# A change to a kernel

A Trainium2 kernel in raw Bass. Each change is traced through the code before it is run; then its result is given, and at the end why.

## The inputs

From the reference program:

~~~python
D_MODEL = 1024
BATCH = 1
SEQ = 256
DEPTH = 1
HEAD_DIM = 64
N_FOX_HEADS = D_MODEL // 128
N_DIFF_HEADS = D_MODEL // 256
DIFF_V_DIM = 2 * HEAD_DIM
FOX_WIDTH = N_FOX_HEADS * HEAD_DIM
DIFF_QK_WIDTH = N_DIFF_HEADS * 2 * HEAD_DIM
DIFF_WIDTH = N_DIFF_HEADS * DIFF_V_DIM
MIX_WIDTH = FOX_WIDTH + DIFF_WIDTH
FOX_Q0 = 0
FOX_K0 = FOX_Q0 + FOX_WIDTH
FOX_V0 = FOX_K0 + FOX_WIDTH
FOX_F0 = FOX_V0 + FOX_WIDTH
DIFF_Q0 = FOX_F0 + N_FOX_HEADS
DIFF_K0 = DIFF_Q0 + DIFF_QK_WIDTH
DIFF_V0 = DIFF_K0 + DIFF_QK_WIDTH
IN_WIDTH = DIFF_V0 + DIFF_WIDTH
BLOCK_Q = 128
NUM_BUCKETS = 32
MAX_DISTANCE = 128
N_EXPERTS = 32
TOP_K = 4
D_FF = D_MODEL
SWIGLU_ALPHA = 1.702
SWIGLU_LIMIT = 7.0
MOE_BLOCK = 256
PLE_DIM = 256
NORM_EPS = 1e-6
NEG_INF = -1e30
kernel_name = 'hybrid_fox_diffattn_moe_ple'
_drawn_inputs = setup_inputs
def setup_inputs(seed: int = 0) -> dict:
    key = jax.random.key(seed)
    ks = jax.random.split(key, 26)
    f32 = jnp.float32
    nrm = lambda k, shape, s: jax.random.normal(k, shape, f32) * s
    gain = lambda k, shape: 1.0 + 0.02 * jax.random.normal(k, shape, f32)
    return {
        'x': nrm(ks[0], (BATCH, SEQ, D_MODEL), 1.0),
        'p': nrm(ks[1], (DEPTH, BATCH, SEQ, PLE_DIM), 1.0),
        'rel_bias': nrm(ks[2], (NUM_BUCKETS, N_DIFF_HEADS), 0.3),
        'g_attn': gain(ks[3], (DEPTH, D_MODEL)),
        'w_in': nrm(ks[4], (DEPTH, D_MODEL, IN_WIDTH), D_MODEL ** -0.5),
        'b_f': 3.0 + 0.5 * jax.random.normal(ks[5], (DEPTH, N_FOX_HEADS), f32),
        'g_fox_q': gain(ks[6], (DEPTH, HEAD_DIM)),
        'g_fox_k': gain(ks[7], (DEPTH, HEAD_DIM)),
        'g_diff_q': gain(ks[8], (DEPTH, HEAD_DIM)),
        'g_diff_k': gain(ks[9], (DEPTH, HEAD_DIM)),
        'lambda_q1': nrm(ks[10], (DEPTH, HEAD_DIM), 0.1),
        'lambda_k1': nrm(ks[11], (DEPTH, HEAD_DIM), 0.1),
        'lambda_q2': nrm(ks[12], (DEPTH, HEAD_DIM), 0.1),
        'lambda_k2': nrm(ks[13], (DEPTH, HEAD_DIM), 0.1),
        'g_subln': gain(ks[14], (DEPTH, DIFF_V_DIM)),
        'w_out': nrm(ks[15], (DEPTH, MIX_WIDTH, D_MODEL), MIX_WIDTH ** -0.5),
        'g_mlp': gain(ks[16], (DEPTH, D_MODEL)),
        'w_router': nrm(ks[17], (DEPTH, D_MODEL, N_EXPERTS), D_MODEL ** -0.5),
        'b_router': nrm(ks[18], (DEPTH, N_EXPERTS), 0.01),
        'w1': nrm(ks[19], (DEPTH, N_EXPERTS, D_MODEL, 2 * D_FF), D_MODEL ** -0.5),
        'b1': nrm(ks[20], (DEPTH, N_EXPERTS, 2 * D_FF), 0.01),
        'w2': nrm(ks[21], (DEPTH, N_EXPERTS, D_FF, D_MODEL), D_FF ** -0.5),
        'b2': nrm(ks[22], (DEPTH, N_EXPERTS, D_MODEL), 0.01),
        'g_ple': gain(ks[23], (DEPTH, D_MODEL)),
        'w_ple_gate': nrm(ks[24], (DEPTH, D_MODEL, D_MODEL), D_MODEL ** -0.5),
        'w_ple_proj': nrm(ks[25], (DEPTH, PLE_DIM, D_MODEL), PLE_DIM ** -0.5),
    }
def setup_inputs(seed=0):
    import zlib
    import numpy as np
    out = dict(_drawn_inputs(seed))
    spreads = {}
    factors = {'g_fox_q': 5.014,
     'g_fox_k': 5.149,
     'lambda_q1': 6.816,
     'g_subln': 2.746,
     'b1': 8.0,
     'b2': 8.0,
     'g_ple': 200.0,
     'b_router': 2.892}
    for name, (base, spread) in spreads.items():
        noise = np.random.default_rng([zlib.crc32(name.encode()), seed]).standard_normal(out[name].shape)
        drawn = base * np.exp(spread * noise) if base else spread * noise
        out[name] = __import__('jax').numpy.asarray(drawn.astype(out[name].dtype))
    for name, factor in factors.items():
        out[name] = (out[name] * factor).astype(out[name].dtype)
    return out
~~~

## The kernel

This version passes the check below. Parts that the changes do not touch are left out, as marked.

~~~python
import numpy as np
import concourse.bass as bass
from concourse import mybir
from concourse.alu_op_type import AluOpType as ALU
from contextlib import ExitStack
F32 = mybir.dt.float32
I32 = mybir.dt.int32
U32 = mybir.dt.uint32
ACT = mybir.ActivationFunctionType
X = mybir.AxisListType.X
P = 128
T = 256
TT = T // P
D = 1024
KD = D // P
FOX_HEADS, DIFF_HEADS, HD, DV = 8, 4, 64, 128
AUG = HD + 2
FOX_F0 = 3 * FOX_HEADS * HD
GROUP = 512
GROUP_COL = [0, 512, 1024, FOX_F0 + 8, FOX_F0 + 520, FOX_F0 + 1032]
UNITS = 12
QK_UNITS = [0, 1, 2, 3, 6, 7, 8, 9]
V_UNITS = [4, 5, 10, 11]
EPS = 1e-6
NEG = -1e30
LAM_INIT = 0.8 - 0.6 * 1.0
ALPHA, LIMIT = 1.702, 7.0
BUCKETS, VROW = 32, 384
E = 32
TOPK = 4
SLOTS = 64
MORE = T // SLOTS - 1
EXTRA = T * TOPK // SLOTS
ITEMS = E + EXTRA
COLS = ITEMS + 2
RING = 12
CH = 2048
EARLY = 5
ORDER = ([("proj", 0), ("cum", 0)]
         + [s for u in range(1, 5) for s in (("proj", u), ("qkT", u - 1))]
         + [("proj", 5), ("sc", 0), ("sc", 1)]
         + [("proj", 6), ("pt", 0), ("pt", 1), ("sc", 2), ("sc", 3)]
         + [("proj", 7), ("qkT", 6), ("pv", 0), ("pv", 1), ("pt", 2), ("pt", 3), ("sc", 4), ("sc", 5)]
         + [("proj", 8), ("qkT", 7), ("pv", 2), ("pv", 3), ("pt", 4), ("pt", 5), ("sc", 6), ("sc", 7)]
# ... lines 45 to 50 left out
def spread(ap, axis, n):
    dims = [list(d) for d in ap.ap]
    dims.insert(axis, [0, n])
    return bass.AP(ap.tensor, ap.offset, dims)
class Turns:
    def __init__(self, eng, sem):
        self.eng, self.sem, self.n, self.base = eng, sem, 0, 0
    def step(self, ins):
        ins.then_inc(self.sem, 1)
        self.n += 1
    def link(self, ins):
        self.step(ins)
        self.eng.wait_ge(self.sem, self.base + self.n)
def build(nc, a, out):
    with ExitStack() as ctx:
        def sb(name, shape, dt=F32):
            return ctx.enter_context(nc.sbuf_tensor(name, shape, dt))
        def sem(name):
            return ctx.enter_context(nc.semaphore(name))
        ring = sb("ring", [P, RING, CH])
        wide = sb("wide", [P, KD, D])
        hres = sb("hres", [P, TT, D])
        xn = sb("xn", [P, TT, D])
        aT = sb("aT", [P, KD, T])
        junk = aT[:, :, :].rearrange("p k t -> p (k t)").rearrange("p (h n) -> p h n", h=TT)
# ... lines 76 to 88 left out
        ssq, rstd, mhalf = cut(TT), cut(TT), cut(8)
# ... lines 90 to 120 left out
        S = [at(10528, VROW), at(10912, VROW), at(0, VROW), at(VROW, VROW)]
        PT = [at(11296, VROW), at(11680, VROW)]
        sq = at(12064, GROUP)
        b1r, b2r = at(1056, 2 * D), at(3104, D)
        pin, pT = at(3104, TT, 256), at(3616, TT, T)
        hT = at(0, 4, P)
        o = [4128]
        def take(*shape):
            v = at(o[0], *shape)
            o[0] += int(np.prod(shape))
            return v
        wp = take(TT, D)
# ... lines 133 to 140 left out
        M = take(TT, E)
# ... lines 142 to 146 left out
        mid_junk = at(5152, TT, D)
        bcol = at(672, 1)
        lT = at(712, T)
        halfsum = dms
# ... lines 151 to 153 left out
        Y = [ctx.enter_context(nc.psum_tensor(f"sum{i}", [P, 512], F32)) for i in range(4)]
        H = ctx.enter_context(nc.psum_tensor("hidden", [P, 1024], F32))
        GB = ctx.enter_context(nc.psum_tensor("tokens", [P, 512], F32))
        TB = ctx.enter_context(nc.psum_tensor("outputs", [P, 512], F32))
        B = Y + [H[:, 0:512], H[:, 512:1024], GB, TB]
        skew = nc.dram_tensor("skew", (P, DIFF_HEADS * VROW), F32, kind="Internal").ap()
        names = """consts_made mhalf_made gain_ones gain_scaled masked_bucket vec_loaded head_loaded wf_loaded router_loaded
            gcols_T gcols_ready vrow_T vrow_ready skew_stored t5_loaded
            sums_ready mean_ready pow_done xn_ready xT_done xT_ready
            fT_done fT_copied f_done z_ready fe_ready logf_ready cum_done c_ready lam_ready lam_exp
            proj_done sq_ready qk_scaled v_copied qk_ready turned turned_copied
            sc_done sc_masked sc_max exp_done comb_ready pt_done pt_copied pv_done pv_taken dsum_ready
            mixT_done mixT_copied wout_loaded out_done res_ready
            logitsT_done lT_ready logits_done top_ready mask_ready gate_exp ranks_done ranks_taken extra_ready byexpert_T byexpert_ready offs_done
            items_ready tables_done tables_ready iotas_made b_loaded b_used
            b1_cleared gt_cleared chunk_used sel_ready sg_ready expert_ready gath_done gath_taken glu_ready sig_ready
            hid_ready hT_done hT_taken out_taken sgt_done sgt_taken comb_done
            gate_loaded tail_loaded y_taken pT_done pT_ready pp_done gate_done sigmoid_ready gated y_final stored
            dve_turn act_turn pool_turn""".split()
        s = {n: sem(n) for n in names}
        x_loaded = [sem(f"x_loaded{i}") for i in range(TT)]
        win_loaded = [sem(f"win_loaded{i}") for i in range(RING)]
        chunk_loaded = [sem(f"chunk_loaded{i}") for i in range(RING)]
        w_in = a["w_in"][0]
        w1, w2 = a["w1"][0], a["w2"][0]
        def rows(ap):
            return ap.rearrange("(k p) n -> p k n", p=P)
        def unit_free(eng, u):
            if u in QK_UNITS:
                eng.wait_ge(s["qk_scaled"], QK_UNITS.index(u) + 1)
            else:
                eng.wait_ge(s["v_copied"], V_UNITS.index(u) + 1)
        turned_after, n_turned = {}, 0
        for step, i in ORDER:
# ... lines 188 to 194 left out
        def buf(i):
            return i % 2 if i < 8 else i % 4
        def first_buf(job):
            return job % 2 if job < 8 else 2 * (job % 2)
        def first_sum(job):
            return job % 2 if job < 8 else 2 * (job - 8)
        TRB = B[4:6]
        early = [wide[:, 2 * c:2 * c + 2, :].rearrange("p k n -> p (k n)") for c in range(4)]
        early.append(aT[:, :, :].rearrange("p k t -> p (k t)"))
        block = ctx.enter_context(nc.Block())
        @block.sync
        def _(sp):
            x, pe_in = a["x"][0], a["p"][0, 0]
            for tt in range(TT):
                sp.dma_start(hres[:, tt, :], x[tt * P:(tt + 1) * P, :]).then_inc(x_loaded[tt], 16)
            for c in range(RING):
                g, half = c // 2, c % 2
                if c == 0:
                    sp.wait_ge(s["vec_loaded"], 16 * 5)
                if c == 2:
                    sp.wait_ge(s["wf_loaded"], 16 * 2)
                    sp.wait_ge(s["head_loaded"], 16 * 11)
                src = rows(w_in[half * 512:(half + 1) * 512, GROUP_COL[g]:GROUP_COL[g] + GROUP])
                sp.dma_start(ring[:, c, :].rearrange("p (k n) -> p k n", k=4), src).then_inc(win_loaded[c], 16)
            sp.dma_start(wide[:, :, :], rows(a["w_out"][0])).then_inc(s["wout_loaded"], 16)
            def load(e, c, dst):
                if c < KD:
# ... lines 222 to 226 left out
            def load_item(e, before, chunks=range(RING)):
                for c in chunks:
                    before(c)
                    load(e, c, ring[:, c, :])
# ... lines 231 to 242 left out
            sp.dma_start(wp, rows(a["w_ple_proj"][0])).then_inc(s["tail_loaded"], 16)
            sp.dma_start(pin, pe_in.rearrange("(t p) n -> p t n", p=P)).then_inc(s["tail_loaded"], 16)
            for c in range(EARLY):
                sp.wait_ge(chunk_loaded[c], 32)
                sp.wait_ge(s["chunk_used"], c + 1)
                load(2, c, ring[:, c, :])
            load_item(1, lambda c: sp.wait_ge(s["chunk_used"], c + 1), range(EARLY, RING))
            load_item(2, lambda c: sp.wait_ge(s["chunk_used"], RING + c + 1), range(EARLY, RING))
            with sp.Fori(3, E) as e:
                load_item(e, lambda c: sp.wait_ge(s["chunk_used"], (e - 1) * RING + (c + 1)))
            sp.wait_ge(s["tables_ready"], 1)
            n = sp.value_load(ints[0:1, EXTRA:EXTRA + 1], min_val=0, max_val=EXTRA)
            with sp.If(n > 0):
                with sp.Fori(0, (n + 1) // 2 * 2) as i:
                    e = sp.value_load(ints[0:1, bass.ds(i, 1)], min_val=0, max_val=E - 1)
                    load_item(e, lambda c: sp.wait_ge(s["chunk_used"], (i + (E - 1)) * RING + (c + 1)))
            sp.wait_ge(s["chunk_used"], RING + EARLY)
            sp.dma_start(wide[:, :, :], rows(a["w_ple_gate"][0])).then_inc(s["gate_loaded"], 16)
            for q in range(4):
                tt, half = q // 2, q % 2
                sp.wait_ge(s["y_final"], q + 1)
                sp.dma_start(out[0, tt * P:(tt + 1) * P, half * 512:(half + 1) * 512],
                             xn[:, tt, half * 512:(half + 1) * 512]).then_inc(s["stored"], 16)
            sp.wait_ge(s["stored"], 64)
        @block.gpsimd
        def _(pool):
            g = nc.gpsimd
            tn = Turns(pool, s["pool_turn"])
            g.memset(mhalf, -0.5).then_inc(s["mhalf_made"], 1)
            g.memset(ident[:, :], 0.0).then_inc(s["pool_turn"], 1)
            g.memset(ones[:, :], 1.0).then_inc(s["pool_turn"], 1)
            g.memset(fmask, 0.0).then_inc(s["pool_turn"], 1)
            tn.n = 3
            pool.wait_ge(s["pool_turn"], 3)
            g.affine_select(out=ident[:, :], in_=ident[:, :], compare_op=ALU.not_equal, fill=1.0, base=0,
                            pattern=[[-1, P]], channel_multiplier=1).then_inc(s["consts_made"], 1)
            g.affine_select(out=upper[:, :], in_=ones[:, :], compare_op=ALU.is_ge, fill=0.0, base=0,
                            pattern=[[1, P]], channel_multiplier=-1).then_inc(s["consts_made"], 1)
            g.affine_select(out=fmask[:, P:T], in_=fmask[:, P:T], compare_op=ALU.is_ge, fill=NEG, base=0,
                            pattern=[[-1, P]], channel_multiplier=1).then_inc(s["consts_made"], 1)
            pows = {"norm": [(ssq[:, tt:tt + 1], rstd[:, tt:tt + 1]) for tt in range(TT)],
                    "qk": [(ms, qr)], "sub": [(dms, dr)]}
            k = 0
            def power(src, dst):
                nonlocal k
                k += 1
                pool.wait_ge(s["mean_ready"], k)
                g.tensor_tensor(dst, src, mhalf[:, 0:src.shape[1]], ALU.pow).then_inc(s["pow_done"], 1)
            for pair in pows["norm"]:
                power(*pair)
            pool.wait_ge(s["vrow_ready"], 1)
            pool.dma_start(skew[:, :].rearrange("p (h n) -> h p n", h=DIFF_HEADS),
                           spread(vrow[0:DIFF_HEADS, :], 1, P)).then_inc(s["skew_stored"], 16)
            n = DIFF_HEADS * VROW
            back = bass.AP(skew.tensor, skew.offset + P - 1, [[n - 1, P], [VROW, DIFF_HEADS], [1, T]])
            for step, i in ORDER:
                if (step, i) == ("proj", 6):
                    pool.wait_ge(s["skew_stored"], 16)
                    pool.dma_start(t5, back).then_inc(s["t5_loaded"], 16)
                if step == "proj" and i in QK_UNITS:
                    power(*pows["qk"][0])
                if step == "pv" and i >= 8:
                    power(*pows["sub"][0])
            pool.wait_ge(s["pv_done"], 12)
            pool.wait_ge(s["sc_masked"], 16)
            g.iota(iota1, [[1, SLOTS]], base=1, channel_multiplier=0,
                   allow_small_or_imprecise_dtypes=True).then_inc(s["iotas_made"], 1)
            g.iota(iotae, [[1, E]], base=0, channel_multiplier=0,
                   allow_small_or_imprecise_dtypes=True).then_inc(s["iotas_made"], 1)
            g.iota(iota16, [[1, EXTRA]], base=0, channel_multiplier=0,
                   allow_small_or_imprecise_dtypes=True).then_inc(s["iotas_made"], 1)
            g.iota(iotap, [[0, 1]], base=0, channel_multiplier=1,
                   allow_small_or_imprecise_dtypes=True).then_inc(s["iotas_made"], 1)
            g.memset(arena[:, 1056:4128], 0.0).then_inc(s["b1_cleared"], 1)
            g.memset(GT, 0.0).then_inc(s["gt_cleared"], 1)
            g.memset(outs, 0.0).then_inc(s["out_taken"], 2)
            g.memset(SGT, 0.0).then_inc(s["sgt_taken"], 1)
            for pair in pows["norm"]:
                power(*pair)
            for pair in pows["norm"]:
                power(*pair)
        @block.scalar
        def _(act):
# ... lines 326 to 334 left out
            def sums(tt, scratch):
                c.activation(scratch[:, tt, :], hres[:, tt, :], ACT.Square,
                             accum_out=ssq[:, tt:tt + 1]).then_inc(s["sums_ready"], 1)
# ... lines 338 to 356 left out
            def tr_copy(j, dst, src, scale):
                act.wait_ge(s["turned"], j + 1)
                c.activation(dst, src, ACT.Copy if isinstance(scale, float) else ACT.Identity,
                             scale=scale).then_inc(s["turned_copied"], 1)
            act.wait_ge(s["gain_scaled"], 1)
            j = 0
            for step, i in ORDER:
# ... lines 364 to 390 left out
                elif step == "pt":
                    if i >= 2:
                        act.wait_ge(s["pv_done"], i - 1)
                    tr_copy(j, PT[i % 2], TRB[j % 2][:, 0:VROW], 1.0)
                    j += 1
                elif step == "pv" and i >= 8:
                    act.wait_ge(s["pv_done"], i + 1)
                    act.wait_ge(s["pow_done"], powers_before[step, i])
                    for b in range(TT):
                        ins = c.activation(sq[:, b * DV:(b + 1) * DV], B[6 + i % 2][:, b * DV:(b + 1) * DV],
                                           ACT.Square, scale=rsum[:, first_sum(i), b:b + 1], accum_out=dms[:, b:b + 1])
                        ins.then_inc(s["dsum_ready"], 1)
                elif step == "mix":
                    for tt in range(TT):
                        tr_copy(j, aT[:, 4 * i:4 * i + 4, tt * P:(tt + 1) * P],
                                TRB[j % 2][:, :].rearrange("p (h t) -> p h t", h=4), gsub if i else 1.0)
                        j += 1
            act.dma_start(bcol[0:E, :], a["b_router"].rearrange("a p -> p a")).then_inc(s["router_loaded"], 16)
            for tt in range(TT):
                for half, dst in enumerate((halfsum, ssq)):
                    act.wait_ge(s["res_ready"], 2 * tt + half + 1)
                    cols = slice(half * 512, (half + 1) * 512)
                    c.activation(mid_junk[:, tt, cols], hres[:, tt, cols], ACT.Square,
                                 accum_out=dst[:, tt:tt + 1]).then_inc(s["sums_ready"], 1)
            for tt in range(TT):
                act.wait_ge(s["top_ready"], tt + 1)
                c.activation(e4[:, tt, :], mx8[:, tt, 0:TOPK], ACT.Exp, bias=nv0[:, tt:tt + 1],
                             accum_out=es[:, tt:tt + 1]).then_inc(s["gate_exp"], 1)
            act.wait_ge(s["tables_ready"], 1)
            n = act.value_load(ints[0:1, EXTRA:EXTRA + 1], min_val=0, max_val=EXTRA)
            with act.Fori(0, (n + 1) // 2 + E // 2) as p:
                for i in range(2):
                    act.wait_ge(s["glu_ready"], 2 * p + (i + 1))
                    c.activation(sig, glu, ACT.Sigmoid, scale=ALPHA).then_inc(s["sig_ready"], 1)
                    if i == 0:
                        act.wait_ge(s["sgt_done"], p + 1)
                        c.copy(SGT.rearrange("p a t -> p (a t)"), GB[:, :]).then_inc(s["sgt_taken"], 1)
                    act.wait_ge(s["hT_done"], 2 * p + (i + 1))
                    c.copy(hT.rearrange("p k c -> p (k c)"), TB[:, :]).then_inc(s["hT_taken"], 1)
                    act.wait_ge(s["chunk_used"], 2 * RING * p + (i + 1) * RING)
                    c.copy(outs[0:SLOTS, i, :], TB[0:SLOTS, :])
                    c.copy(outs[SLOTS:P, 1 - i, :], TB[SLOTS:P, :]).then_inc(s["out_taken"], 1)
            for tt in range(TT):
                act.wait_ge(s["y_taken"], 2 * tt + 2)
                sums(tt, junk)
            for q in range(4):
                act.wait_ge(s["gate_done"], q + 1)
                c.activation(ring[:, q, 0:512], Y[q][:, :], ACT.Sigmoid).then_inc(s["sigmoid_ready"], 1)
        @block.tensor
        def _(pe):
            mm, tr = nc.tensor.matmul, nc.tensor.transpose
            pe.wait_ge(s["consts_made"], 2)
            pe.wait_ge(s["vec_loaded"], 16 * 5)
            tr(B[0][:, 0:3 * KD], grow[0:3 * KD, :], ident[0:3 * KD, 0:3 * KD]).then_inc(s["gcols_T"], 1)
            pe.wait_ge(s["masked_bucket"], 1)
            mm(B[7][0:DIFF_HEADS, 0:VROW], relb[0:BUCKETS + 1, :], bucket[0:BUCKETS + 1, :],
               start=True, stop=True).then_inc(s["vrow_T"], 1)
            def turn_x(k, tt, banks):
                pe.wait_ge(s["xn_ready"], TT * k + tt + 1)
                for b in range(2):
                    for m in range(4):
                        ins = tr(banks[2 * tt + b][:, m * P:(m + 1) * P],
                                 xn[:, tt, (4 * b + m) * P:(4 * b + m + 1) * P], ident[:, :])
                    ins.then_inc(s["xT_done"], 1)
            for tt in range(TT):
                turn_x(0, tt, B[2:6])
# ... lines 457 to 468 left out
            def bank_turn():
                if j >= 2:
                    pe.wait_ge(s["turned_copied"], j - 1)
                return TRB[j % 2]
# ... lines 473 to 578 left out
            def turn_logits(tt):
                pe.wait_ge(s["lT_ready"], tt + 1)
                tr(B[5][:, T + tt * E:T + (tt + 1) * E], lT[0:E, tt * P:(tt + 1) * P],
                   ident[0:E, 0:E]).then_inc(s["logits_done"], 1)
# ... lines 583 to 593 left out
            turn_logits(1)
            pe.wait_ge(s["mask_ready"], 1)
            mm(B[2][:, 0:E], upper[:, :], M[:, 0, :], start=True, stop=True)
            mm(B[2][:, E:2 * E], ones[:, :], M[:, 0, :], start=True, stop=False)
            mm(B[3][0:E, 0:1], M[:, 0, :], ones[:, 0:1], start=True, stop=False)
            pe.wait_ge(s["mask_ready"], 2)
            mm(B[2][:, E:2 * E], upper[:, :], M[:, 1, :], start=False, stop=True)
            mm(B[3][0:E, 0:1], M[:, 1, :], ones[:, 0:1], start=False, stop=True).then_inc(s["ranks_done"], 1)
            def gather(b):
                for k in range(4):
                    for tt in range(TT):
                        ins = mm(GB[:, k * P:(k + 1) * P], xn[:, tt, (4 * b + k) * P:(4 * b + k + 1) * P],
                                 Sel[:, tt, :], start=(k == 0 and tt == 0), stop=(tt == 1), skip_group_check=True)
                ins.then_inc(s["gath_done"], 1)
            def combine():
                for q in range(4):
                    tt, half = q // 2, q % 2
                    ins = mm(Y[q][:, :], SGT[:, half, tt * P:(tt + 1) * P], outs[:, half, :],
                             start=False, stop=False, skip_group_check=True)
                ins.then_inc(s["comb_done"], 1)
            pe.wait_ge(s["ranks_taken"], 1)
            for q, table in enumerate((P1i, Gi)):
                for tt in range(TT):
                    ins = tr(B[4][0:E, q * T + tt * P:q * T + (tt + 1) * P], table[:, tt, 0:E], ident[:, :])
            ins.then_inc(s["byexpert_T"], 1)
            pe.wait_ge(s["extra_ready"], 1)
            mm(B[5][0:E, 0:1], upper[0:E, 0:E], extra[0:E, :], start=True, stop=True)
            mm(B[5][0:1, 1:2], ones[0:E, 0:1], extra[0:E, :], start=True, stop=True).then_inc(s["offs_done"], 1)
            pe.wait_ge(s["sel_ready"], 1)
            gather(0)
            pe.wait_ge(s["b_loaded"], 32)
            pe.wait_ge(s["byexpert_ready"], 1)
            for q in range(4):
                tt, half = q // 2, q % 2
                ins = mm(Y[q][:, :], GT[:, tt * P:(tt + 1) * P], b2r[:, half * 512:(half + 1) * 512],
                         start=True, stop=False, skip_group_check=True)
            ins.then_inc(s["b_used"], 1)
            pe.wait_ge(s["items_ready"], 1)
            w = EXTRA + 2
# ... lines 633 to 645 left out
            def pair(p, first=False):
                def chunk(c, i):
                    return early[c] if first and i == 1 and c < EARLY else ring[:, c, :]
                for i in range(2):
                    if i == 0:
                        pe.wait_ge(s["expert_ready"], p + 1)
                    for g in range(2):
                        for u in range(2):
                            c0 = u * D + g * 512
                            mm(H[u * SLOTS:(u + 1) * SLOTS, g * 512:(g + 1) * 512],
                               expert1[:, i * SLOTS:(i + 1) * SLOTS], b1r[:, c0:c0 + 512], start=True, stop=False)
                    for k in range(KD):
                        if i == 0 and k % 4 == 0:
                            pe.wait_ge(s["gath_taken"], 2 * p + (k // 4 + 1))
                        pe.wait_ge(chunk_loaded[k], (2 * p + (i + 1)) * 16)
                        for g in range(2):
                            for u in range(2):
                                c0 = u * D + g * 512
                                ins = mm(H[u * SLOTS:(u + 1) * SLOTS, g * 512:(g + 1) * 512],
                                         xsel[:, k, i * SLOTS:(i + 1) * SLOTS], chunk(k, i)[:, c0:c0 + 512],
                                         start=False, stop=(k == KD - 1))
                        ins.then_inc(s["chunk_used"], 1)
                    if i == 0:
                        pe.wait_ge(s["out_taken"], 2 * p + 2)
                        pe.wait_ge(s["sgt_taken"], p + 1)
                        combine()
                        pe.wait_ge(s["sg_ready"], p + 1)
                        for v in range(2):
                            for tt in range(TT):
                                ins = tr(GB[:, (2 * v + tt) * P:(2 * v + tt + 1) * P],
                                         SG[:, tt, v * SLOTS:v * SLOTS + P], ident[:, :])
                        ins.then_inc(s["sgt_done"], 1)
                    else:
                        pe.wait_ge(s["sel_ready"], p + 2)
                        pe.wait_ge(s["sgt_taken"], p + 2)
                        gather(0)
                    pe.wait_ge(s["hid_ready"], 2 * p + (i + 1))
                    if i:
                        pe.wait_ge(s["out_taken"], 2 * p + 3)
                    for k in range(4):
                        ins = tr(TB[:, k * P:(k + 1) * P], prod[:, k * P:(k + 1) * P], ident[:, :])
                    ins.then_inc(s["hT_done"], 1)
                    if i:
                        pe.wait_ge(s["gath_taken"], 2 * p + 3)
                        gather(1)
                    pe.wait_ge(s["hT_taken"], 2 * p + (i + 1))
                    for k in range(KD):
                        c = KD + k // 2
                        if k % 2 == 0:
                            pe.wait_ge(chunk_loaded[c], (2 * p + (i + 1)) * 16)
                        for u in range(2):
                            c0 = (k % 2) * D + (u ^ i) * 512
                            ins = mm(TB[u * SLOTS:(u + 1) * SLOTS, :],
                                     hT[:, k % 4, (k // 4) * SLOTS:(k // 4 + 1) * SLOTS], chunk(c, i)[:, c0:c0 + 512],
                                     start=(k == 0), stop=(k == KD - 1))
                        if k % 2:
                            ins.then_inc(s["chunk_used"], 1)
            pair(0, first=True)
            with pe.Fori(1, pairs) as p:
                pair(p)
            pe.wait_ge(s["tail_loaded"], 32)
            pe.wait_ge(s["gath_taken"], pairs * 2 + 2)
            for k in range(2):
                for tt in range(TT):
                    ins = tr(GB[:, k * T + tt * P:k * T + (tt + 1) * P], pin[:, tt, k * P:(k + 1) * P], ident[:, :])
            ins.then_inc(s["pT_done"], 1)
            pe.wait_ge(s["out_taken"], pairs * 2 + 2)
            pe.wait_ge(s["sgt_taken"], pairs + 1)
            combine()
            pe.wait_ge(s["pT_ready"], 1)
            for q in range(4):
                tt, half = q // 2, q % 2
                for k in range(2):
                    ins = mm(B[4 + q][:, :], pT[:, k, tt * P:(tt + 1) * P], wp[:, k, half * 512:(half + 1) * 512],
                             start=(k == 0), stop=(k == 1))
            ins.then_inc(s["pp_done"], 1)
            for tt in range(TT):
                turn_x(2, tt, Y)
            pe.wait_ge(s["gate_loaded"], 16)
            for q in range(4):
                tt, half = q // 2, q % 2
                pe.wait_ge(s["xT_ready"], 8 + max(q + 1, 2 * tt + 2))
                for k in range(KD):
                    ins = mm(Y[q][:, :], aT[:, k, tt * P:(tt + 1) * P], wide[:, k, half * 512:(half + 1) * 512],
                             start=(k == 0), stop=(k == KD - 1))
                ins.then_inc(s["gate_done"], 1)
        @block.vector
        def _(dve):
            v = nc.vector
            tn = Turns(dve, s["dve_turn"])
            v.memset(gains, 1.0).then_inc(s["gain_ones"], 1)
            v.memset(relb[BUCKETS:BUCKETS + 1, :], NEG).then_inc(s["masked_bucket"], 1)
            n_pow = 0
            def request(ins):
                nonlocal n_pow
                n_pow += 1
                ins.then_inc(s["mean_ready"], 1)
            def mean(dst, src, n):
                request(v.tensor_scalar(dst, src, 1.0 / n, EPS, ALU.mult, ALU.add))
            def norm_mean(k, tt):
                sq_sum = ssq[:, tt:tt + 1]
                if k == 1:
                    dve.wait_ge(s["sums_ready"], TT + 2 * tt + 1)
                    part = halfsum[:, tt:tt + 1]
                    tn.link(v.tensor_scalar(part, part, 1.0 / D, EPS, ALU.mult, ALU.add))
                    dve.wait_ge(s["sums_ready"], TT + 2 * tt + 2)
                    request(v.scalar_tensor_tensor(out=sq_sum, in0=sq_sum, scalar=1.0 / D, in1=part,
                                                   op0=ALU.mult, op1=ALU.add))
                else:
                    dve.wait_ge(s["sums_ready"], (3 * TT if k else 0) + tt + 1)
                    mean(sq_sum, sq_sum, D)
            def norm_rows(k, tt):
                dve.wait_ge(s["pow_done"], n_pow)
                v.tensor_scalar(xn[:, tt, :], hres[:, tt, :], rstd[:, tt:tt + 1], None,
                                ALU.mult).then_inc(s["xn_ready"], 1)
            def norm_cols(k, tt, banks):
                for b in range(2):
                    dve.wait_ge(s["xT_done"], 4 * k + 2 * tt + b + 1)
                    v.tensor_tensor(aT[:, 4 * b:4 * b + 4, tt * P:(tt + 1) * P],
                                    banks[2 * tt + b][:, :].rearrange("p (k t) -> p k t", k=4),
                                    spread(gcols[:, KD * k + 4 * b:KD * k + 4 * b + 4], 2, P),
                                    ALU.mult).then_inc(s["xT_ready"], 1)
            def head_constants():
                dve.wait_ge(s["head_loaded"], 16 * 11)
                tn.link(v.tensor_tensor(lamp, lamv[:, 0:4:2, :], lamv[:, 1:4:2, :], ALU.mult))
                v.tensor_reduce(lam[:, 0:2], lamp, X, ALU.add).then_inc(s["lam_ready"], 1)
                v.tensor_scalar(gq66[0:HD], gq66[0:HD], HD ** -0.5, None, ALU.mult)
                v.tensor_scalar(gq2, gq2, HD ** -0.5, None, ALU.mult)
                v.tensor_scalar(gsub, gsub, 1.0 - LAM_INIT, None, ALU.mult).then_inc(s["gain_scaled"], 1)
# ... lines 775 to 778 left out
            v.tensor_copy(gcols[:, :], B[0][:, 0:3 * KD]).then_inc(s["gcols_ready"], 1)
# ... lines 780 to 783 left out
            v.tensor_copy(fT[0:8, :], B[6][0:8, 0:T]).then_inc(s["fT_copied"], 1)
# ... lines 785 to 789 left out
            v.tensor_tensor(zn, z, zn, ALU.min).then_inc(s["z_ready"], 1)
# ... lines 791 to 796 left out
            v.tensor_tensor(logf, zlow, ze, ALU.subtract).then_inc(s["logf_ready"], 1)
# ... lines 798 to 838 left out
                    v.tensor_tensor(w[:, P:VROW], bank[:, P:VROW], bias, ALU.add).then_inc(s["sc_masked"], 1)
# ... lines 840 to 878 left out
                v.tensor_tensor(h, B[q][:, :], h, ALU.add).then_inc(s["res_ready"], 1)
# ... lines 880 to 889 left out
                v.tensor_scalar(nv0[:, tt:tt + 1], m8[:, 0:1], -1.0, None, ALU.mult).then_inc(s["top_ready"], 1)
# ... lines 891 to 895 left out
                v.tensor_reduce(M[:, tt, :], o4.rearrange("p j e -> p e j"), X, ALU.add).then_inc(s["mask_ready"], 1)
# ... lines 897 to 926 left out
            def of_pair(table, i):
                cols = table[:, :, bass.ds(i, 2)]
                return spread(cols, 3, SLOTS)
            def four(t, n):
                return t[:, :, 0:n * SLOTS].rearrange("p t (i c) -> p t i c", i=n)
            def select(i):
                v.tensor_tensor(four(Sel, 2), spread(spread(iota1, 1, 2), 1, TT), of_pair(P1i, i),
                                ALU.is_equal).then_inc(s["sel_ready"], 1)
# ... lines 935 to 938 left out
            def bias_of(i):
                v.tensor_copy(expert1.rearrange("p (i c) -> p i c", i=2),
                              spread(Eall[:, bass.ds(i, 2)], 2, SLOTS)).then_inc(s["expert_ready"], 1)
            def take_tokens(b):
                v.tensor_tensor(xsel[:, 4 * b:4 * b + 4, :], GB[:, :].rearrange("p (k c) -> p k c", k=4),
                                spread(gcols[:, KD + 4 * b:KD + 4 * b + 4], 2, P),
                                ALU.mult).then_inc(s["gath_taken"], 1)
# ... lines 946 to 949 left out
            v.tensor_reduce(extra[0:E], over[0:E], X, ALU.add).then_inc(s["extra_ready"], 1)
# ... lines 951 to 954 left out
            v.tensor_copy(arena[0:E, 0:2 * T], B[4][0:E, :]).then_inc(s["byexpert_ready"], 1)
# ... lines 956 to 968 left out
            for r in range(MORE):
# ... lines 970 to 972 left out
                if r < MORE - 1:
                    tn.link(ins)
            ins.then_inc(s["items_ready"], 1)
            weigh(0)
            bias_of(0)
            dve.wait_ge(s["gath_done"], 1)
            take_tokens(0)
            dve.wait_ge(s["tables_done"], 1)
            w = EXTRA + 2
            v.tensor_copy(P1i[:, :, E:COLS], TB[:, 0:TT * w].rearrange("p (t i) -> p t i", t=TT))
            v.tensor_copy(Gi[:, :, E:COLS], TB[:, TT * w:2 * TT * w].rearrange("p (t i) -> p t i", t=TT))
            v.tensor_copy(ints[0:1, 0:EXTRA], TB[0:1, 4 * w:4 * w + EXTRA]).then_inc(s["tables_ready"], 1)
            dve.wait_ge(s["gath_done"], 2)
            take_tokens(1)
            dve.wait_ge(s["tables_ready"], 1)
            n = dve.value_load(ints[0:1, EXTRA:EXTRA + 1], min_val=0, max_val=EXTRA)
            pairs = (n + 1) // 2 + E // 2
            before, per = tn.n, 4
            with dve.Fori(0, pairs) as p:
                tn.base, tn.n = p * per + before, 0
                for i in range(2):
                    dve.wait_ge(s["chunk_used"], 2 * RING * p + (i * RING + KD))
                    v.tensor_scalar(glu, H[:, 0:1024:2], LIMIT, None, ALU.min).then_inc(s["glu_ready"], 1)
                    tn.link(v.tensor_scalar(lin, H[:, 1:1024:2], -LIMIT, LIMIT, ALU.max, ALU.min))
                    tn.link(v.scalar_tensor_tensor(out=lin, in0=lin, scalar=1.0, in1=glu, op0=ALU.add,
                                                   op1=ALU.mult))
                    dve.wait_ge(s["sig_ready"], 2 * p + (i + 1))
                    v.tensor_tensor(prod, lin, sig, ALU.mult).then_inc(s["hid_ready"], 1)
                    if i == 0:
                        select(2 * p + 2)
                        dve.wait_ge(s["sel_ready"], p + 2)
                        dve.wait_ge(s["sgt_done"], p + 1)
                        weigh(2 * p + 2)
                    else:
                        bias_of(2 * p + 2)
                        for b in range(2):
                            dve.wait_ge(s["gath_done"], 2 * p + (b + 3))
                            take_tokens(b)
                assert tn.n == per
            dve.wait_ge(s["pT_done"], 1)
            v.tensor_copy(pT, GB[:, :].rearrange("p (k t) -> p k t", k=2)).then_inc(s["pT_ready"], 1)
            dve.wait_ge(s["comb_done"], pairs + 1)
            for q in range(4):
                tt, half = q // 2, q % 2
                h = hres[:, tt, half * 512:(half + 1) * 512]
                v.tensor_tensor(h, Y[q][:, :], h, ALU.add).then_inc(s["y_taken"], 1)
            for tt in range(TT):
                norm_mean(2, tt)
                norm_rows(2, tt)
            for tt in range(TT):
                norm_cols(2, tt, Y)
            dve.wait_ge(s["pp_done"], 1)
            for q in range(4):
                tt, half = q // 2, q % 2
                g = ring[:, q, 0:512]
                dve.wait_ge(s["sigmoid_ready"], q + 1)
                v.tensor_tensor(g, B[4 + q][:, :], g, ALU.mult).then_inc(s["gated"], 1)
                dve.wait_ge(s["gated"], q + 1)
                v.tensor_tensor(xn[:, tt, half * 512:(half + 1) * 512], g,
                                hres[:, tt, half * 512:(half + 1) * 512], ALU.add).then_inc(s["y_final"], 1)
INPUTS = ["x", "p", "rel_bias", "g_attn", "w_in", "b_f", "g_fox_q", "g_fox_k", "g_diff_q", "g_diff_k",
          "lambda_q1", "lambda_k1", "lambda_q2", "lambda_k2", "g_subln", "w_out", "g_mlp", "w_router", "b_router",
          "w1", "b1", "w2", "b2", "g_ple", "w_ple_gate", "w_ple_proj"]
def bucket_table():
    table = np.zeros((BUCKETS + 1, VROW), np.float32)
    exact = BUCKETS // 2
# ... lines 1039 to 1048 left out
def kernel(**inputs):
# ... lines 1050 to 1055 left out
    for name, v in named.items():
        arrays[f"in_{name}"] = v
        args[name] = nc.dram_tensor(f"in_{name}", v.shape, mybir.dt.from_np(v.dtype), kind="ExternalInput").ap()
    out = nc.dram_tensor("out_dram", (1, T, D), F32, kind="ExternalOutput").ap()
# ... lines 1060 to 1062 left out
~~~

## The check

Each version is built for the chip and then run in the instruction-level simulator with its race detector on. The run must end, and the outputs must be finite and agree with the reference within bounds. A version can fail by a data race, a semaphore race, a deadlock, NaN or inf, wrong values, a read of memory that it has not written, or a refusal by the build. The simulator fills memory that was never written with NaN and refuses most reads of bytes that still belong to an earlier tile. The race detector takes semaphore waits and drains, with what follows from them, as order. Queue order serves between TensorE's matmuls and transposes, except in the row-tile case below; on another engine it does not order a compute instruction's write after an earlier compute instruction's read, whatever the distance. It also counts as data races, when nothing orders them, two engines on one PSUM bank and 32-partition quadrant, reads included; two matmuls from different row tiles of one tiling mode into one bank and quadrant; and two Pool instructions in which different Q7 cores both read or both write the same 16 partitions, the cores being counted from each operand's start partition. A wait on an engine's compute instruction covers its earlier compute instructions. Most reads of SBUF or PSUM bytes last written under another tensor's name are refused, padding included.

## Change 1, to the kernel above

~~~diff
--- before.py
+++ after.py
@@ -35,6 +35,8 @@
 COLS = ITEMS + 2
 RING = 12
 CH = 2048
+PLE_PAIR = 8
+PARTS = [(0, 0, 512), (0, 512, 512), (1, 0, 512), (1, 512, 256), (1, 768, 256)]
 EARLY = 5
 ORDER = ([("proj", 0), ("cum", 0)]
          + [s for u in range(1, 5) for s in (("proj", u), ("qkT", u - 1))]
@@ -157,18 +159,16 @@
         TB = ctx.enter_context(nc.psum_tensor("outputs", [P, 512], F32))
         B = Y + [H[:, 0:512], H[:, 512:1024], GB, TB]
         skew = nc.dram_tensor("skew", (P, DIFF_HEADS * VROW), F32, kind="Internal").ap()
-        names = """consts_made mhalf_made gain_ones gain_scaled masked_bucket vec_loaded head_loaded wf_loaded router_loaded
-            gcols_T gcols_ready vrow_T vrow_ready skew_stored t5_loaded
-            sums_ready mean_ready pow_done xn_ready xT_done xT_ready
-            fT_done fT_copied f_done z_ready fe_ready logf_ready cum_done c_ready lam_ready lam_exp
-            proj_done sq_ready qk_scaled v_copied qk_ready turned turned_copied
-            sc_done sc_masked sc_max exp_done comb_ready pt_done pt_copied pv_done pv_taken dsum_ready
-            mixT_done mixT_copied wout_loaded out_done res_ready
-            logitsT_done lT_ready logits_done top_ready mask_ready gate_exp ranks_done ranks_taken extra_ready byexpert_T byexpert_ready offs_done
-            items_ready tables_done tables_ready iotas_made b_loaded b_used
-            b1_cleared gt_cleared chunk_used sel_ready sg_ready expert_ready gath_done gath_taken glu_ready sig_ready
-            hid_ready hT_done hT_taken out_taken sgt_done sgt_taken comb_done
-            gate_loaded tail_loaded y_taken pT_done pT_ready pp_done gate_done sigmoid_ready gated y_final stored
+        names = """consts_made mhalf_made gain_ones gain_scaled masked_bucket vec_loaded head_loaded wf_loaded
+            router_loaded gcols_T gcols_ready vrow_T vrow_ready skew_stored t5_loaded sums_ready mean_ready
+            pow_done xn_ready xT_done xT_ready fT_done fT_copied f_done z_ready fe_ready logf_ready cum_done
+            lam_ready lam_exp proj_done sq_ready qk_scaled v_copied qk_ready turned turned_copied sc_done
+            sc_masked sc_max exp_done comb_ready pv_done pv_taken dsum_ready wout_loaded out_done res_ready
+            logitsT_done lT_ready logits_done top_ready mask_ready gate_exp ranks_done ranks_taken extra_ready
+            byexpert_T byexpert_ready offs_done items_ready tables_done tables_ready iotas_made b_loaded b_used
+            b1_cleared gt_cleared chunk_used sel_ready sg_ready expert_ready gath_done gath_taken glu_ready
+            sig_ready hid_ready hT_done hT_taken out_taken sgt_done sgt_taken y_done gate_loaded tail_loaded
+            y_taken pT_done pT_ready pp_done pp_taken ple_ready gate_done sigmoid_ready gated y_final stored
             dve_turn act_turn pool_turn""".split()
         s = {n: sem(n) for n in names}
         x_loaded = [sem(f"x_loaded{i}") for i in range(TT)]
@@ -199,6 +199,9 @@
         def first_sum(job):
             return job % 2 if job < 8 else 2 * (job - 8)
         TRB = B[4:6]
+        def gate_bank(tt, c0, n):
+            bank = Y[0] if (tt, c0, n) == PARTS[-1] else B[4 + 2 * tt + c0 // 512]
+            return bank[:, 0:n]
         early = [wide[:, 2 * c:2 * c + 2, :].rearrange("p k n -> p (k n)") for c in range(4)]
         early.append(aT[:, :, :].rearrange("p k t -> p (k t)"))
         block = ctx.enter_context(nc.Block())
@@ -258,12 +261,10 @@
                     load_item(e, lambda c: sp.wait_ge(s["chunk_used"], (i + (E - 1)) * RING + (c + 1)))
             sp.wait_ge(s["chunk_used"], RING + EARLY)
             sp.dma_start(wide[:, :, :], rows(a["w_ple_gate"][0])).then_inc(s["gate_loaded"], 16)
-            for q in range(4):
-                tt, half = q // 2, q % 2
+            for q, (tt, c0, n) in enumerate(PARTS):
                 sp.wait_ge(s["y_final"], q + 1)
-                sp.dma_start(out[0, tt * P:(tt + 1) * P, half * 512:(half + 1) * 512],
-                             xn[:, tt, half * 512:(half + 1) * 512]).then_inc(s["stored"], 16)
-            sp.wait_ge(s["stored"], 64)
+                sp.dma_start(out[0, tt * P:(tt + 1) * P, c0:c0 + n], xn[:, tt, c0:c0 + n]).then_inc(s["stored"], 16)
+            sp.wait_ge(s["stored"], 16 * len(PARTS))
         @block.gpsimd
         def _(pool):
             g = nc.gpsimd
@@ -288,6 +289,7 @@
                 k += 1
                 pool.wait_ge(s["mean_ready"], k)
                 g.tensor_tensor(dst, src, mhalf[:, 0:src.shape[1]], ALU.pow).then_inc(s["pow_done"], 1)
+            pool.wait_ge(s["mhalf_made"], 1)
             for pair in pows["norm"]:
                 power(*pair)
             pool.wait_ge(s["vrow_ready"], 1)
@@ -406,12 +408,14 @@
                                 TRB[j % 2][:, :].rearrange("p (h t) -> p h t", h=4), gsub if i else 1.0)
                         j += 1
             act.dma_start(bcol[0:E, :], a["b_router"].rearrange("a p -> p a")).then_inc(s["router_loaded"], 16)
-            for tt in range(TT):
-                for half, dst in enumerate((halfsum, ssq)):
-                    act.wait_ge(s["res_ready"], 2 * tt + half + 1)
-                    cols = slice(half * 512, (half + 1) * 512)
-                    c.activation(mid_junk[:, tt, cols], hres[:, tt, cols], ACT.Square,
-                                 accum_out=dst[:, tt:tt + 1]).then_inc(s["sums_ready"], 1)
+            def half_sums(ready, scratch):
+                for tt in range(TT):
+                    for half, dst in enumerate((halfsum, ssq)):
+                        act.wait_ge(s[ready], 2 * tt + half + 1)
+                        cols = slice(half * 512, (half + 1) * 512)
+                        c.activation(scratch[:, tt, cols], hres[:, tt, cols], ACT.Square,
+                                     accum_out=dst[:, tt:tt + 1]).then_inc(s["sums_ready"], 1)
+            half_sums("res_ready", mid_junk)
             for tt in range(TT):
                 act.wait_ge(s["top_ready"], tt + 1)
                 c.activation(e4[:, tt, :], mx8[:, tt, 0:TOPK], ACT.Exp, bias=nv0[:, tt:tt + 1],
@@ -430,12 +434,10 @@
                     act.wait_ge(s["chunk_used"], 2 * RING * p + (i + 1) * RING)
                     c.copy(outs[0:SLOTS, i, :], TB[0:SLOTS, :])
                     c.copy(outs[SLOTS:P, 1 - i, :], TB[SLOTS:P, :]).then_inc(s["out_taken"], 1)
-            for tt in range(TT):
-                act.wait_ge(s["y_taken"], 2 * tt + 2)
-                sums(tt, junk)
-            for q in range(4):
+            half_sums("y_taken", ring[:, 5:7, 0:D])
+            for q, (tt, c0, n) in enumerate(PARTS):
                 act.wait_ge(s["gate_done"], q + 1)
-                c.activation(ring[:, q, 0:512], Y[q][:, :], ACT.Sigmoid).then_inc(s["sigmoid_ready"], 1)
+                c.activation(ring[:, q, 0:n], gate_bank(tt, c0, n), ACT.Sigmoid).then_inc(s["sigmoid_ready"], 1)
         @block.tensor
         def _(pe):
             mm, tr = nc.tensor.matmul, nc.tensor.transpose
@@ -605,12 +607,13 @@
                         ins = mm(GB[:, k * P:(k + 1) * P], xn[:, tt, (4 * b + k) * P:(4 * b + k + 1) * P],
                                  Sel[:, tt, :], start=(k == 0 and tt == 0), stop=(tt == 1), skip_group_check=True)
                 ins.then_inc(s["gath_done"], 1)
-            def combine():
+            def combine(last=False):
                 for q in range(4):
                     tt, half = q // 2, q % 2
                     ins = mm(Y[q][:, :], SGT[:, half, tt * P:(tt + 1) * P], outs[:, half, :],
                              start=False, stop=False, skip_group_check=True)
-                ins.then_inc(s["comb_done"], 1)
+                    if last:
+                        ins.then_inc(s["y_done"], 1)
             pe.wait_ge(s["ranks_taken"], 1)
             for q, table in enumerate((P1i, Gi)):
                 for tt in range(TT):
@@ -701,32 +704,39 @@
                         if k % 2:
                             ins.then_inc(s["chunk_used"], 1)
             pair(0, first=True)
-            with pe.Fori(1, pairs) as p:
+            with pe.Fori(1, PLE_PAIR + 1) as p:
                 pair(p)
             pe.wait_ge(s["tail_loaded"], 32)
-            pe.wait_ge(s["gath_taken"], pairs * 2 + 2)
+            pe.wait_ge(s["gath_taken"], PLE_PAIR * 2 + 4)
             for k in range(2):
                 for tt in range(TT):
                     ins = tr(GB[:, k * T + tt * P:k * T + (tt + 1) * P], pin[:, tt, k * P:(k + 1) * P], ident[:, :])
             ins.then_inc(s["pT_done"], 1)
-            pe.wait_ge(s["out_taken"], pairs * 2 + 2)
-            pe.wait_ge(s["sgt_taken"], pairs + 1)
-            combine()
             pe.wait_ge(s["pT_ready"], 1)
             for q in range(4):
                 tt, half = q // 2, q % 2
+                if q >= 2:
+                    pe.wait_ge(s["pp_taken"], q - 1)
                 for k in range(2):
-                    ins = mm(B[4 + q][:, :], pT[:, k, tt * P:(tt + 1) * P], wp[:, k, half * 512:(half + 1) * 512],
-                             start=(k == 0), stop=(k == 1))
-            ins.then_inc(s["pp_done"], 1)
-            for tt in range(TT):
-                turn_x(2, tt, Y)
+                    ins = mm(B[4 + half][:, :], pT[:, k, tt * P:(tt + 1) * P],
+                             wp[:, k, half * 512:(half + 1) * 512], start=(k == 0), stop=(k == 1))
+                ins.then_inc(s["pp_done"], 1)
+            pe.wait_ge(s["pp_taken"], 4)
+            with pe.Fori(PLE_PAIR + 1, pairs) as p:
+                pair(p)
+            pe.wait_ge(s["out_taken"], pairs * 2 + 2)
+            pe.wait_ge(s["sgt_taken"], pairs + 1)
+            combine(last=True)
+            pe.wait_ge(s["gath_taken"], pairs * 2 + 2)
+            turn_x(2, 0, Y)
             pe.wait_ge(s["gate_loaded"], 16)
-            for q in range(4):
-                tt, half = q // 2, q % 2
-                pe.wait_ge(s["xT_ready"], 8 + max(q + 1, 2 * tt + 2))
+            for q, (tt, c0, n) in enumerate(PARTS):
+                if q == 1:
+                    turn_x(2, 1, Y)
                 for k in range(KD):
-                    ins = mm(Y[q][:, :], aT[:, k, tt * P:(tt + 1) * P], wide[:, k, half * 512:(half + 1) * 512],
+                    if k % 4 == 0:
+                        pe.wait_ge(s["xT_ready"], 8 + 2 * tt + k // 4 + 1)
+                    ins = mm(gate_bank(tt, c0, n), aT[:, k, tt * P:(tt + 1) * P], wide[:, k, c0:c0 + n],
                              start=(k == 0), stop=(k == KD - 1))
                 ins.then_inc(s["gate_done"], 1)
         @block.vector
@@ -744,15 +754,16 @@
                 request(v.tensor_scalar(dst, src, 1.0 / n, EPS, ALU.mult, ALU.add))
             def norm_mean(k, tt):
                 sq_sum = ssq[:, tt:tt + 1]
-                if k == 1:
-                    dve.wait_ge(s["sums_ready"], TT + 2 * tt + 1)
+                if k:
+                    before = (2 * k - 1) * TT + 2 * tt
+                    dve.wait_ge(s["sums_ready"], before + 1)
                     part = halfsum[:, tt:tt + 1]
                     tn.link(v.tensor_scalar(part, part, 1.0 / D, EPS, ALU.mult, ALU.add))
-                    dve.wait_ge(s["sums_ready"], TT + 2 * tt + 2)
+                    dve.wait_ge(s["sums_ready"], before + 2)
                     request(v.scalar_tensor_tensor(out=sq_sum, in0=sq_sum, scalar=1.0 / D, in1=part,
                                                    op0=ALU.mult, op1=ALU.add))
                 else:
-                    dve.wait_ge(s["sums_ready"], (3 * TT if k else 0) + tt + 1)
+                    dve.wait_ge(s["sums_ready"], tt + 1)
                     mean(sq_sum, sq_sum, D)
             def norm_rows(k, tt):
                 dve.wait_ge(s["pow_done"], n_pow)
@@ -988,7 +999,7 @@
             n = dve.value_load(ints[0:1, EXTRA:EXTRA + 1], min_val=0, max_val=EXTRA)
             pairs = (n + 1) // 2 + E // 2
             before, per = tn.n, 4
-            with dve.Fori(0, pairs) as p:
+            def pair(p):
                 tn.base, tn.n = p * per + before, 0
                 for i in range(2):
                     dve.wait_ge(s["chunk_used"], 2 * RING * p + (i * RING + KD))
@@ -1009,27 +1020,41 @@
                             dve.wait_ge(s["gath_done"], 2 * p + (b + 3))
                             take_tokens(b)
                 assert tn.n == per
+            with dve.Fori(0, PLE_PAIR + 1) as p:
+                pair(p)
             dve.wait_ge(s["pT_done"], 1)
             v.tensor_copy(pT, GB[:, :].rearrange("p (k t) -> p k t", k=2)).then_inc(s["pT_ready"], 1)
-            dve.wait_ge(s["comb_done"], pairs + 1)
+            aside = junk[:, 0, :]
             for q in range(4):
                 tt, half = q // 2, q % 2
+                dst = wp[:, 1, :] if tt else aside
+                dve.wait_ge(s["pp_done"], 4 if tt else q + 1)
+                v.tensor_copy(dst[:, half * 512:(half + 1) * 512], B[4 + half][:, :]).then_inc(s["pp_taken"], 1)
+            dve.wait_ge(s["pp_taken"], 2)
+            v.tensor_copy(wp[:, 0, :], aside).then_inc(s["ple_ready"], 1)
+            with dve.Fori(PLE_PAIR + 1, pairs) as p:
+                pair(p)
+            def add_experts(q):
+                tt, half = q // 2, q % 2
                 h = hres[:, tt, half * 512:(half + 1) * 512]
+                dve.wait_ge(s["y_done"], q + 1)
                 v.tensor_tensor(h, Y[q][:, :], h, ALU.add).then_inc(s["y_taken"], 1)
-            for tt in range(TT):
-                norm_mean(2, tt)
-                norm_rows(2, tt)
+            for q in range(3):
+                add_experts(q)
+            norm_mean(2, 0)
+            add_experts(3)
+            norm_rows(2, 0)
+            norm_mean(2, 1)
+            norm_rows(2, 1)
             for tt in range(TT):
                 norm_cols(2, tt, Y)
-            dve.wait_ge(s["pp_done"], 1)
-            for q in range(4):
-                tt, half = q // 2, q % 2
-                g = ring[:, q, 0:512]
+            dve.wait_ge(s["ple_ready"], 1)
+            for q, (tt, c0, n) in enumerate(PARTS):
+                g = ring[:, q, 0:n]
                 dve.wait_ge(s["sigmoid_ready"], q + 1)
-                v.tensor_tensor(g, B[4 + q][:, :], g, ALU.mult).then_inc(s["gated"], 1)
+                v.tensor_tensor(g, wp[:, tt, c0:c0 + n], g, ALU.mult).then_inc(s["gated"], 1)
                 dve.wait_ge(s["gated"], q + 1)
-                v.tensor_tensor(xn[:, tt, half * 512:(half + 1) * 512], g,
-                                hres[:, tt, half * 512:(half + 1) * 512], ALU.add).then_inc(s["y_final"], 1)
+                v.tensor_tensor(xn[:, tt, c0:c0 + n], g, hres[:, tt, c0:c0 + n], ALU.add).then_inc(s["y_final"], 1)
 INPUTS = ["x", "p", "rel_bias", "g_attn", "w_in", "b_f", "g_fox_q", "g_fox_k", "g_diff_q", "g_diff_k",
           "lambda_q1", "lambda_k1", "lambda_q2", "lambda_k2", "g_subln", "w_out", "g_mlp", "w_router", "b_router",
           "w1", "b1", "w2", "b2", "g_ple", "w_ple_gate", "w_ple_proj"]
~~~

### Trace

1. The hunks, in order.
 - Constants `PLE_PAIR = 8` and `PARTS` (five output parts).
 - Semaphore names: `c_ready`, `pt_done`, `pt_copied`, `mixT_done`, `mixT_copied`, `comb_done` go; `y_done`, `pp_taken`, `ple_ready` come.
 - `gate_bank`: gate outputs in `B[4..7]` and `Y[0]`.
 - SP: five stores, final wait of 80.
 - Pool: a wait on `mhalf_made`.
 - ACT: `half_sums` used twice, the second time with scratch `ring[:, 5:7, 0:D]`; five sigmoids.
 - PE: `combine(last)`; the pair loop split after pair 8, with the PLE projection between, in H; gate loop over `PARTS`.
 - DVE: `norm_mean` takes the two-half form for k = 2; pair loop split; projection parked in `junk[:, 0, :]` and `wp`; reordered tail.

2. Removed names. No printed line of the new version uses the six names. Left-out lines could name some of them; that cannot be checked here.

3. Split of the loops. PE runs `pair(0)` and `Fori(1, 9)`, so pairs 0..8; DVE runs `Fori(0, 9)`, the same nine. `gath_taken` gets 2 before the loop and 2 per pair: 2 + 18 = 20. PE waits `PLE_PAIR * 2 + 4` = 20 before transposing `pin` into GB, so GB has been read. Pair 9 first writes GB in its SG transposes, after `pe.wait_ge(s["pT_ready"], 1)`. The counts agree.

4. Is H free for the projection? In pair 8, i = 1, PE waits `hid_ready` 18, posted by the `prod` instruction, which follows both DVE reads of H. The projection then writes `B[4]`, `B[5]`, `B[4]`, `B[5]`. For q = 2 PE waits `pp_taken` 1, for q = 3 it waits 2. DVE copies q = 0 at `pp_done` 1, q = 1 at 2, then waits 4 for q = 2. No circle appears: PE reaches 4 from `pp_taken` 1 and 2 alone. Pair 9 refills H only after `pp_taken` 4.

5. Does a DVE write to `wp` meet a PE read of it? The first two copies go to `aside`; writes to `wp[:, 1, :]` wait `pp_done` 4, when the last projection matmul is finished. `wp[:, 0, :]` is written after that and after `pp_taken` 2, which orders the read of `aside`. `aside` is the first half of `aT`, which was `early[4]` in pair 0; those PE reads precede `pp_done`.
 `norm_cols` later rewrites `aT`. On DVE, queue order does not cover a write after a read, but the `tn.link` waits in pair 9 wait on later DVE instructions, which covers the copy out of `aside`.

6. Scratch in the ring. `half_sums("y_taken", ...)` writes ring chunks 5 and 6; the sigmoids write chunks 0..4. ACT starts after `y_taken`, which follows `y_done` from the last combine, after every PE read of the ring; PE's own `chunk_loaded` waits cover the loads. Disjoint and ordered.

7. Counts for the statistic. `sums_ready`: 2 from k = 0, 4 from k = 1. For k = 2, `before = 3 * 2 + 2 * tt` gives waits 7, 8 and then 9, 10. ACT needs `y_taken` 1, 2 for the first two; DVE has added q = 0..2 by then. `add_experts(3)` is issued before `norm_mean(2, 1)` needs sum 10. `n_pow` is counted in trace order, so `norm_rows(2, 0)` waits for the right power. These close.

8. Banks in the tail. `gate_bank` yields B[4], B[5], GB, TB, Y[0]. H is past its last `hid_ready`; GB is covered by `gath_taken` `pairs * 2 + 2`; TB by `out_taken` `pairs * 2 + 2`. `turn_x(2, 0, Y)` waits `xn_ready` 5, posted after all four adds have read Y. The last part reuses Y[0] after `xT_ready` 9, when `norm_cols` has read it. The PSUM page of the Trainium skill makes two engines on one bank and quadrant an error; every change of engine here has a wait.

9. The new user of `tn`. In the old version the k = 2 path was `mean(sq_sum, sq_sum, D)`, with no `tn` call, so nothing used `tn` after the pair loop. Now k = 2 runs `tn.link(v.tensor_scalar(part, part, ...))`. What do `tn.base` and `tn.n` hold there? `pair(p)` sets `tn.base, tn.n = p * per + before, 0`, and the body ends with `tn.n == 4`. Nothing sets either again after `with dve.Fori(PLE_PAIR + 1, pairs) as p`.
 So the first link after the loop makes `tn.n` 5 and waits `dve_turn >= p * 4 + before + 5`, with p the loop's own variable used outside the loop.

10. Numbers for that wait. Take pairs = 16. The real count after the loop is before + 64, and the link's own increment makes it before + 65. If p is read as 15, the wait is before + 60 + 5 = before + 65, which is met. If p is read as 16, the value that ends the count, the wait is before + 69. The only later increment is the link in `norm_mean(2, 1)`, on the same engine behind this wait, so 69 can never arrive. `part` is never used, PE waits `xn_ready` 5, ACT waits `y_taken` 4, SP waits `y_final`: all engines stand.

11. Which reading holds? The wait is built after the loop from `p * per + before`, an expression over the loop register. A counted loop ordinarily raises its register and then compares it with the end, which leaves `pairs` in it. A copy of p made at the top of each trip would leave `pairs - 1` and save the code by coincidence. The printed lines do not show which, and no other printed line uses a loop variable after its loop. Inside the loops the base is right on either reading: p = 0 gives before + 1, p = 8 gives before + 33, and p = 9 gives before + 37, after nine trips of four.

12. Remaining places. The stores: 5 × 16 = 80 matches `16 * len(PARTS)`. Final `xn` writes follow `sigmoid_ready` and thus the PE transposes of the same row tile. `wp` and `g` are SBUF operands at partition 0, and widths agree at 512 or 256. `dms` and `ssq` come from `cut`, which is left out.

13. Weighing. Buffers, banks and the other counts close. One place does not: the `tn.link` in `norm_mean(2, 0)` relies on a loop variable past its loop, with no reset of `tn`. On the ordinary reading of the register it waits four increments too high and DVE never goes on. The forecast is a hang after the last pair; a pass remains possible if the variable keeps its last trip's value, in which case the riskiest access is the DVE write to `wp`, closed by `dve.wait_ge(s["pp_done"], 4 if tt else q + 1)`.

Verdict before the run: it deadlocks (chance of passing: 39 in 100).

### Result

The version passed the check.

## Why change 1 passed

A near version failed with a data race:

~~~text
PsumBankConflict: PSUM bank conflict (core 0): Activation READ(outputs) and the earlier PE WRITE(outputs) both use PSUM bank 7, partitions 0-31, and nothing orders them: the earlier instruction is PE instruction #2655 and engine Activation is only synchronized with PE instructions through #2647.
Prior Instruction I-2014 :  PE Matmult out=[dt.float32@outputs_set+256:[[512, 128], [1, 256]]] in=[dt.float32@wide_set+7936:[[8192, 128], [1, 256]], dt.float32@aT_set+1920:[[2048, 128], [1, 128]]] start_tensor_calc=False stop_tensor_calc=True tile_size=(128, 128) tile_position=(0, 0)  update:S[gate_done]++1
[cut]
~~~

From that version to this one (the hunks that bear on the fault; 2 others are left out):

~~~diff
--- before.py
+++ after.py
@@ -203,5 +201,6 @@
         TRB = B[4:6]
         def gate_bank(tt, c0, n):
-            return B[4 + 2 * tt + c0 // 512][:, c0 % 512:c0 % 512 + n]
+            bank = Y[0] if (tt, c0, n) == PARTS[-1] else B[4 + 2 * tt + c0 // 512]
+            return bank[:, 0:n]
         early = [wide[:, 2 * c:2 * c + 2, :].rearrange("p k n -> p (k n)") for c in range(4)]
         early.append(aT[:, :, :].rearrange("p k t -> p (k t)"))
~~~

The easiest place to break is where the last two parts of `PARTS`, `(1, 512, 256)` and `(1, 768, 256)`, put their gate sums. In the near version, `B[4 + 2 * tt + c0 // 512]` gives index 7 for both. They are two halves of one bank, `outputs` (TB).

ACT starts the fourth sigmoid at `gate_done` 4, which orders nothing about PE's fifth group. The message shows that clash: the PE write lies at `outputs_set+256`, with `wide_set+7936` (k = 7, c0 = 768) and `aT_set+1920` (k = 7, tt = 1). It is the last matmul of the fifth part. The ACT read is likely the fourth part's sigmoid. Disjoint columns do not help: by the check's rule, stated also on the Trainium skill's PSUM page, two engines conflict by bank and 32-partition quadrant.

Here `bank = Y[0] if (tt, c0, n) == PARTS[-1] else ...` separates them. `Y[0]` is free by then. `turn_x(2, 0, Y)` wrote it, `norm_cols` read it and posted `xT_ready` 9, and PE waits for 8 + 0 + 0 + 1 = 9 before the first part. `turn_x(2, 1, Y)` writes only `Y[2]` and `Y[3]`. The sigmoid reads `Y[0]` at `gate_done` 5, and no later PE instruction writes it.

On a chip. No chip run of this version is shown, and a pass in the simulator leaves that open.

The trace in hindsight. Steps 9 and 10 give the wait correctly for either value of p; steps 11 and 13 went wrong. They turned `tn.link(v.tensor_scalar(part, part, 1.0 / D, EPS, ALU.mult, ALU.add))`, with `tn.base` left at `p * per + before`, into a hang by assuming that p holds `pairs` after its loop. Step 11's "ordinarily raises its register" was an unsupported premise; it even admitted that the printed lines do not decide. The threshold is before + 65 if p keeps its last value, for pairs = 16, and that equals the count after the link.

The run shows that the wait is met; it likely keeps the last trip's value. The near version's PE reached the last gate group, which in this version needs `xT_ready` from behind that link; two of the near version's hunks are left out, so whether it has the same link is not shown. No printed line forced a hang, so the verdict should not have rested on it.

Step 8 listed the right banks and closed `Y[0]` correctly, but never said why two parts in TB would conflict. Step 13 named the `wp` write as the riskiest access instead.

To carry over. When an output is cut into smaller parts that one engine reads while TensorE goes on to the next, give consecutive parts different PSUM banks and check that the borrowed bank's last reader is waited for. Do not forecast a hang from an assumed value of a loop variable after its loop.
